# A change to a kernel

A Trainium2 kernel in raw Bass. Each change is traced through the code before it is run; then its result is given, and at the end why.

## The inputs

From the reference program:

~~~python
D_MODEL = 1024
BATCH = 1
SEQ = 1024
DEPTH = 1
EPS = 1e-6
CONV_DIM = 512
CONV_WIDTH = 31
NSA_HEADS = 8
NSA_KV_HEADS = 2
HEAD_DIM = 64
NSA_GROUP = NSA_HEADS // NSA_KV_HEADS
NSA_Q_DIM = NSA_HEADS * HEAD_DIM
NSA_KV_DIM = NSA_KV_HEADS * HEAD_DIM
CMP_LEN = 32
CMP_STRIDE = 16
CMP_HIDDEN = 128
SEL_BLOCK = 64
SEL_TOPK = 16
WINDOW = 512
Q_BLOCK = 128
FORCE_SCORE = 1e4
LRU_DIM = 512
LRU_HEADS = 8
LRU_BLOCK = LRU_DIM // LRU_HEADS
LRU_CONV_WIDTH = 4
LRU_C = 8.0
FFN_DIM = ((-(-8 * D_MODEL // 3)) + 255) // 256 * 256
IN_SIZES = [2 * CONV_DIM, NSA_Q_DIM, 6 * NSA_KV_DIM, 3 * NSA_HEADS, LRU_DIM, LRU_DIM]
IN_DIM = sum(IN_SIZES)
IN_SPLITS = [int(v) for v in np.cumsum(IN_SIZES)[:-1]]
N_BRANCH = 3
kernel_name = "hybrid_conv_nsa_rglru_adaln"
~~~

The reference program's inputs, by name, type and shape:

~~~text
x: float32 [1, 1024, 1024]
c: float32 [1, 1024]
w_mod: float32 [1, 1024, 6144]
b_mod: float32 [1, 6144]
norm_mix: float32 [1, 1024]
norm_ffn: float32 [1, 1024]
w_in: float32 [1, 1024, 3352]
conv_w_dw: float32 [1, 31, 512]
conv_b_dw: float32 [1, 512]
conv_ln_g: float32 [1, 512]
conv_ln_b: float32 [1, 512]
conv_w_out: float32 [1, 512, 1024]
nsa_pe_k: float32 [1, 32, 64]
nsa_w_ck1: float32 [1, 2048, 128]
nsa_w_ck2: float32 [1, 128, 64]
nsa_pe_v: float32 [1, 32, 64]
nsa_w_cv1: float32 [1, 2048, 128]
nsa_w_cv2: float32 [1, 128, 64]
nsa_w_out: float32 [1, 512, 1024]
lru_w_conv: float32 [1, 4, 512]
lru_b_conv: float32 [1, 512]
lru_w_a: float32 [1, 8, 64, 64]
lru_b_a: float32 [1, 512]
lru_w_x: float32 [1, 8, 64, 64]
lru_b_x: float32 [1, 512]
lru_lam: float32 [1, 512]
lru_w_out: float32 [1, 512, 1024]
w_merge: float32 [1, 1024, 3072]
b_merge: float32 [1, 3072]
w_out: float32 [1, 1024, 1024]
w_ffn_in: float32 [1, 1024, 5632]
w_ffn_out: float32 [1, 2816, 1024]
final_norm: float32 [1024]
~~~

## The kernel

This version passes the check below. Parts that the changes do not touch are left out, as marked.

~~~python
from contextlib import ExitStack
import numpy as np
import concourse.bass as bass
from concourse import mybir
F32 = mybir.dt.float32
F32R = mybir.dt.float32r
ALU = mybir.AluOpType
ACT = mybir.ActivationFunctionType
AX = mybir.AxisListType
P = 128
S = 1024
D = 1024
KT = D // P
TT = S // P
HW = 512
EPS = 1e-6
CONV = 512
CC = CONV // P
TAPS = 31
LTAPS = 4
HD = 64
HEADS = 8
CMP_LEN, CMP_STRIDE = 32, 16
NCMP = (S - CMP_LEN) // CMP_STRIDE + 1
# ... lines 25 to 28 left out
SLOPES = [2.0 ** (-8.0 * (h + 1) / HEADS) for h in range(HEADS)]
ROWS = {}
_n = 0
for _name, _len in (("b_mod", 48), ("norm_mix", 8), ("norm_ffn", 8), ("conv_b_dw", 4), ("conv_ln_g", 4),
                    ("conv_ln_b", 4), ("lru_b_conv", 4), ("lru_b_a", 4), ("lru_b_x", 4), ("lru_lam", 4),
                    ("b_merge", 24), ("c", 8)):
    ROWS[_name] = (_n, _len)
    _n += _len
NROWS = _n
LX, LG, QQ, KS_, KW_ = 0, 4, 8, 12, 13
KC_, VC_, VS_, VW_, GA_ = 0, 1, 2, 3, 4
NUX = 14
# ... lines 41 to 43 left out
def build(nc, t, out):
    ctx = ExitStack()
    with ctx:
        base = 16512
        def at(name, shape, dt, kb):
            return nc.alloc_sbuf_tensor_at(name, shape, dt, offset=base + int(kb * KB))
        def sem(name):
            return ctx.enter_context(nc.semaphore(name))
        PS = ctx.enter_context(nc.psum_tensor("PS", [P, 8, HW], F32))
        HH = at("HH", [P, KT, S], F32R, 0)
        HL = at("HL", [P, KT, S], F32R, 32)
        CV = at("CV", [P, CC + 1, S], F32, 64)
        UX = at("UX", [P, NUX, S], F32, 84)
# ... lines 57 to 60 left out
        WM = at("WM", [P, 4, 2 * D], F32, 116)
        ACC0 = at("ACC0", [P, 2 * D], F32, 196)
        HT = at("HT", [P, 2, HW], F32, 190)
        STK = at("STK", [P, 3, P], F32, 194)
        JUNK = at("JUNK", [P, D], F32, 64)
        MP = at("MP", [P, 2, D], F32, 178)
        ACC = at("ACC", [P, D], F32, 186)
# ... lines 68 to 77 left out
        VC = at("VC", [P, P], F32, 149)
        BC = at("BC", [P, TT, NCMP], F32, 149.5)
        BS = at("BS", [P, S], F32, 151.5)
        BW = at("BW", [P, WIN + P], F32, 155.5)
        PB = at("PB", [P, 2, 1728], F32, 178)
        QS = at("QS", [P, S], F32, 191.5)
# ... lines 84 to 90 stand in the diff
        MB = at("MB", [P, 4, S], F32, 178)
        XR = at("XR", [P, S], F32, 152)
        RA = at("RA", [P, S], F32, 194)
        RI = at("RI", [P, S], F32, 198)
        SQ = at("SQ", [P, CC, HW], F32, 194)
        RS = at("RS", [P, 2, HW], F32, 152)
# ... lines 97 to 99 left out
        WOR = at("WOR", [P, 2, 4, HW], F32, 116)
        WOH = [at("WOH0", [P, KT, HW], F32R, 84), at("WOH1", [P, KT, HW], F32R, 132)]
        WOL = [at("WOL0", [P, KT, HW], F32R, 100), at("WOL1", [P, KT, HW], F32R, 180)]
        X1 = at("X1", [P, TT, D], F32, 148)
        XN = at("XN", [P, 4, D], F32, 64)
        HT2 = at("HT2", [P, 2, HW], F32, 80)
# ... lines 106 to 112 left out
        FH = at("FH", [P, 2, S], F32R, 140)
        FL = at("FL", [P, 2, S], F32R, 180)
        SA = at("SA", [P, 2, HW], F32, 188)
        FT = at("FT", [P, 2, HW], F32, 192)
        FNB = at("FNB", [P, D], F32, 64)
        CO = 204.0
        IDENT = at("IDENT", [P, P], F32, CO)
        ONES = at("ONES", [P, P], F32, CO + 0.5)
        COLS = at("COLS", [P, NROWS], F32, CO + 1.0)
        CW = at("CW", [P, CC, TAPS], F32, CO + 1.5)
        LCW = at("LCW", [P, CC, LTAPS], F32, CO + 2.0)
# ... lines 124 to 129 stand in the diff
        GSC, GSH = sm(24, 8), sm(32, 8)
        SPT = [sm(40 + 4 * i, 4) for i in range(6)]
        SP8, NSP8 = sm(64, 4), sm(68, 4)
        ROWOK = sm(72, 1)
        CB = sm(73, 4)
        SLOPE, NSLOPE, QSC = sm(77, 2), sm(98, 2), sm(79, 1)
        NM = [sm(80, 3), sm(83, 3)]
# ... lines 137 to 139 left out
        def col(name, i=0, n=1):
            a = ROWS[name][0] + i
            return COLS[:, a:a + n]
# ... lines 143 to 166 left out
        att_q, att_qsc, att_sc, att_mx, att_ex, att_tg, att_ev, att_pg, att_oo = (
            sem("att_" + n) for n in ("q", "qsc", "sc", "mx", "ex", "tg", "ev", "pg", "oo"))
        att_step, gated, glu_done, conv_steps = sem("att_step"), sem("gated"), sem("glu_done"), sem("conv_steps")
# ... lines 170 to 172 left out
        ln_sum, ln_cent, ln_sq, ln_var, ln_rec, ln_rstd, ln_norm, y_conv_ready = (
            sem("ln_" + n) for n in ("sum", "cent", "sq", "var", "rec", "rstd", "norm", "y"))
        wb_loaded = [sem("wb_loaded0"), sem("wb_loaded1")]
        y_mm, y_used, sum_done, lru_step = sem("y_mm"), sem("y_used"), sem("sum_done"), sem("lru_step")
# ... lines 177 to 182 left out
        f_gate, f_prod, f_hi, f_lo = (sem("f_" + n) for n in ("gate", "prod", "hi", "lo"))
        o_mm, o_added = sem("o_mm"), sem("o_added")
        fn_loaded, rows_ready, out_stored = sem("fn_loaded"), sem("rows_ready"), sem("out_stored")
        def products(pe, bank, w, wl, slot, half, r, a=0, e=3 * KT):
            for n in range(a, e):
                wt, h = ((w, HH), (w, HL), (wl, HH))[n // KT]
                k = n % KT
                last = pe.matmul(PS[:, bank, :], wt[:, slot, k, :], h[:, k, half * HW:(half + 1) * HW],
# ... lines 191 to 193 left out
        def gate(eng, s, value):
            eng.wait_ge(s, value)
            eng.sem_inc(gated, 1)
        class Chain:
            def __init__(c, eng, s, base=0):
                c.eng, c.s, c.base, c.n = eng, s, base, 0
            def link(c, ins):
                c.n += 1
                ins.then_inc(c.s, 1)
                c.eng.wait_ge(c.s, c.base + c.n)
        STEPS = [(qi, g) for qi in reversed(range(TT)) for g in range(2)]
        NST = len(STEPS)
        def tiles(qi):
            lo = max(0, qi - WIN // P)
            return [(0, k, P * k) for k in range(qi + 1)] + \
                   [(1, k, S + P * (k - lo)) for k in range(lo, qi + 1)] + [(2, 0, S + WIN + P)]
# ... lines 210 to 212 left out
        for u in range(NST):
            GI.append(list(range(ng, ng + NGR[u])))
            TI.append(list(range(nt, nt + NGR[u])))
            ng, nt = ng + NGR[u], nt + NGR[u]
            if u % 2 == 0 and u:
                OI[u - 1] = nt
                nt += 1
# ... lines 220 to 230 stand in the diff
        w_mod = t["w_mod"][0].rearrange("(k p) n -> k p n", p=P)
        x_t = t["x"][0].rearrange("(t p) d -> p t d", p=P)
        KV = 2 * CONV + HEADS * HD
        LCOL = KV + 6 * P + 3 * HEADS
        CHUNKS = [(KV, KC_), (KV + P, VC_), (KV + 3 * P, VS_), (KV + 5 * P, VW_), (KV + 6 * P, GA_), (KV + 2 * P, KS_),
                  (KV + 4 * P, KW_)] + [(None, QQ + j) for j in range(4)]
# ... lines 237 to 240 left out
        def _(sp):
            for name, (a, n) in ROWS.items():
                src = t[name] if name == "c" else t[name][0:1, :]
                sp.dma_start(STK[a:a + n, 0, :], src.rearrange("a (r p) -> (a r) p", p=P)).then_inc(stack_loaded, 16)
            for c in range(CC):
                sp.dma_start(STK[TAPS * c:TAPS * (c + 1), 1, :], t["conv_w_dw"][0, :, c * P:(c + 1) * P]).then_inc(stack_loaded, 16)
# ... lines 247 to 253 left out
            def load_first(i):
# ... lines 255 to 257 left out
                if c0 is None:
                    for g in range(2):
                        a = 2 * CONV + g * 4 * HD + (u - QQ) * HD
# ... lines 261 to 284 left out
            with sp.Fori(0, 4) as j:
                for q, c0 in enumerate((0, CONV, LCOL, LCOL + CONV)):
                    sp.wait_ge(r1.lo, LOOPED * j + FIRST + q)
                    sp.dma_start(WR[:], w_in[:, :, bass.ds(j * P + c0, P)]).then_inc(r1.loaded[0], 16)
# ... lines 289 to 291 left out
            def load_gate_chunk(br, c, s_):
                gate(sp, r1.lo, 2 * c + (8 * br + s_ + 27))
                sp.dma_start(WR[:], wm[:, :, bass.ds(c * P + (s_ * 4 * P + (1, 2, 0)[br] * D), P)]).then_inc(r1.loaded[0], 16)
            def load_output_chunk(br, c, s_, first=False):
                if not first:
                    gate(sp, y_mm, 2 * c + (8 * br + s_ - 1))
                cols = bass.ds(c * P + s_ * 4 * P, P)
                if br == 0:
                    for g in range(2):
                        sp.dma_start(WB[g * HD:(g + 1) * HD, s_], wg[g, :, :, cols]).then_inc(wb_loaded[s_], 16)
                else:
                    sp.dma_start(WB[:, s_], wy[br][:, :, cols]).then_inc(wb_loaded[s_], 16)
            def load_merge(br, c):
                for s_ in range(2):
                    load_gate_chunk(br, c, s_)
                    load_output_chunk(br, c, s_)
            def load_wax(c, first=False):
# ... lines 309 to 312 left out
                for a, w in enumerate((t["lru_w_a"], t["lru_w_x"])):
                    for i in range(2):
                        src = w[0, bass.ds(2 * c + i, 1)].rearrange("a i j -> (a i) j")
                        sp.dma_start(WAX[i * HD:(i + 1) * HD, a, i * HD:(i + 1) * HD], src).then_inc(wax_loaded, 16)
# ... lines 317 to 331 left out
            def load_wo(q):
                sp.dma_start(WOR[:, q % 2], wo[:, 4 * (q % 2):4 * (q % 2) + 4, (q // 2) * HW:(q // 2 + 1) * HW]).then_inc(wo_loaded[q % 2], 16)
# ... lines 334 to 347 left out
            def load_ffn(m, first):
                for q in range(4):
                    if not (first and q < 2):
                        gate(sp, r3.lo, 4 * m + q - 1)
                    sp.dma_start(WR3[:, q % 2], wfi[:, :, bass.ds((2 * m + q // 2) * P + (q % 2) * FFN, P)]).then_inc(r3.loaded[q % 2], 16)
                    if q == 1:
# ... lines 354 to 357 left out
                        sp.dma_start(WFR[:], wfo[bass.ds(m, 1), :, :, :].rearrange("a p f n -> p (a f) n")).then_inc(wf_loaded, 16)
# ... lines 359 to 369 left out
        def _(pool):
# ... lines 371 to 374 left out
            for g in range(2):
                pool.memset(SLOPE[:, g:g + 1], SLOPES[4 * g]).then_inc(const_set, 1)
                pool.memset(NSLOPE[:, g:g + 1], -SLOPES[4 * g]).then_inc(const_set, 1)
            for g in range(2):
                pool.wait_ge(const_set, 6 + g)
                pool.memset(QSC[g * HD:(g + 1) * HD, :], HD ** -0.5 / SLOPES[4 * g]).then_inc(const_set, 1)
# ... lines 381 to 408 left out
            def scale(m):
                pool.wait_ge(wf_loaded, 16 * m + 16)
                pool.tensor_tensor(WFR[:], WFR[:], G2B[:].unsqueeze(1).to_broadcast([P, 2, D]), ALU.mult).then_inc(wf_scaled, 1)
# ... lines 412 to 432 left out
        def _(act):
            def stats(src, f, half, junk, waits):
                for i in range(4 * half, 4 * half + 4):
# ... lines 436 to 438 left out
                    act.activation(junk[:], src[:, i, :], ACT.Square, accum_out=SSQ[:, i:i + 1]).then_inc(f.square, 1)
                act.wait_ge(f.recip, half + 1)
                act.activation(RSTD[:, 4 * half:4 * half + 4], RTMP[:, 4 * half:4 * half + 4], ACT.Sqrt).then_inc(f.rstd, 1)
            def form(f, half, scale, shift, ht):
                for b in range(8 * half, 8 * half + 8):
# ... lines 444 to 447 left out
                    act.activation(ht[:, b % 2, :], PS[:, 4 + b % 4, :], ACT.Identity,
                                   bias=shift[:, k:k + 1], scale=scale[:, k:k + 1]).then_inc(f.plain, 1)
# ... lines 450 to 454 left out
            def hi(i, slot, loaded):
                act.wait_ge(r1.loaded[0], loaded)
                act.activation(WH[:, slot], WR[:], ACT.Copy).then_inc(r1.hi, 1)
            def put(i, dst, bank, func=ACT.Copy):
                for half in range(2):
                    act.wait_ge(r1.mm, 2 * i + 1 + half)
                    act.activation(dst[:, half * HW:(half + 1) * HW], PS[:, bank + half, :], func).then_inc(r1.out, 1)
# ... lines 462 to 464 left out
            def hidden(a):
                act.wait_ge(cmp_mm, a + 1)
                ch.link(act.activation(CB[:, a:a + 1], PS[:, 7, 0:1], ACT.Copy))
# ... lines 468 to 478 left out
            for i in range(FIRST):
                put(i, UX[:, CHUNKS[i][1], :], 2 * (i % 2))
                hi(i + 2, i % 2, LANDS[i + 2] if i + 2 < FIRST else 16 * (i + 3) + EXTRA)
                if i == 5:
                    for b in range(4):
                        act.wait_ge(vt_turned, b + 1)
                        act.activation(V[:, 4 * (b % 2):4 * (b % 2) + 4, b // 2, :], PS[:, 4 + b, :].rearrange("p (t f) -> p t f", t=4),
                                       ACT.Copy).then_inc(v_ready, 1)
# ... lines 487 to 489 left out
                    act.activation(gates[:, :, 0:2], logits[:, :, 1:3], ACT.Sigmoid).then_inc(v_ready, 1)
                    act.activation(gates[:, :, 2:3], logits[:, :, 0:1], ACT.Sigmoid).then_inc(v_ready, 1)
# ... lines 492 to 494 left out
                if i == 7:
                    act.wait_ge(cmp2_mm, 1)
                    act.activation(KC[:, 0:NCMP], PS[:, 5, 0:NCMP], ACT.Copy).then_inc(kvc_ready, 1)
# ... lines 498 to 501 left out
            act.activation(VC[0:NCMP, :], PS[0:NCMP, 5, 0:P], ACT.Copy).then_inc(kvc_ready, 1)
            act.wait_ge(r1.out, 2 * FIRST)
            act.wait_ge(const_set, 10)
            act.activation(QS[:], UX[:, QQ, :], ACT.Copy, scale=QSC).then_inc(att_q, 1)
            act.wait_ge(att_q, 1)
            with act.Fori(0, 4) as j:
                def exps(u):
                    qi, g = STEPS[u]
                    b, K, Kw = u % 2, P * (qi + 1), P * (min(qi, WIN // P) + 1)
                    act.wait_ge(att_mx, NST * j + u + 1)
                    for n, (a, e) in enumerate(((0, K), (S, S + Kw), (S + WIN + P, S + WIN + P + NCMP))):
                        act.activation(PB[:, b, a:e], PB[:, b, a:e], ACT.Exp, bias=NM[b][:, n:n + 1], scale=SLOPE[:, g:g + 1],
                                       accum_out=DEN[b][:, n:n + 1]).then_inc(att_ex, 1)
                def evac(u):
                    qi, g = STEPS[u]
                    n = len(tiles(qi))
                    for k in range(NGR[u]):
# ... lines 519 to 522 left out
                        act.activation(PT[:, GI[u][k] % 2, 0:m, :], PS[:, 4 + TI[u][k] % 2, 0:m * P].rearrange("p (a b) -> p a b", b=P),
                                       ACT.Copy).then_inc(att_ev, 1)
                def put_o(u):
                    qi = STEPS[u][0]
                    gate(act, att_tg, nt * j + OI[u] + 1)
                    act.activation(UX[:, bass.ds(j + QQ, 1), qi * P:(qi + 1) * P], PS[:, 4 + OI[u] % 2, 0:P], ACT.Copy).then_inc(att_ev, 1)
                def put_half(h):
                    q, half = h // 2, h % 2
                    if q == 1 and half == 0:
                        act.wait_ge(glu_done, 2 * j + 1)
                    if q == 3 and half == 0:
                        act.wait_ge(glu_done, 2 * j + 3)
                    cols = slice(half * HW, (half + 1) * HW)
                    dst = (CV[:, bass.ds(j + 1, 1), cols], SG[:, half, :], UX[:, bass.ds(j + LX, 1), cols], UX[:, bass.ds(j + LG, 1), cols])[q]
                    gate(act, r1.mm, 8 * j + (2 * FIRST + h + 1))
# ... lines 538 to 559 stand in the diff
                name_at = (1, 2, 0)[br] * KT + 4 * s_ + ROWS["b_merge"][0]
                bias = COLS[:, bass.ds(c + name_at, 1)]
                for half in range(2):
# ... lines 563 to 569 stand in the diff
            act.wait_ge(lam_abs, 1)
            act.activation(SPT[2], SPT[1], ACT.Exp, scale=-1.0).then_inc(lam_exp, 1)
            def lru(c, first=False):
                sig(0, c, 0, first)
                gate(act, lru_r, c + 1)
                ba, bx = ROWS["lru_b_a"][0], ROWS["lru_b_x"][0]
                act.activation(RA[:], PS[:, 6:8, :], ACT.Sigmoid, bias=COLS[:, bass.ds(c + ba, 1)]).then_inc(lru_rr, 1)
                gate(act, lru_i, c + 1)
                act.activation(RI[:], PS[:, 6:8, :], ACT.Sigmoid, bias=COLS[:, bass.ds(c + bx, 1)]).then_inc(lru_ab, 1)
                x0 = UX[:, bass.ds(c + LX, 1), :]
                act.activation(x0, RA[:], ACT.Tanh, scale=SP8[:, bass.ds(c, 1)]).then_inc(lru_ab, 1)
                gate(act, lru_ab, 3 * c + 2)
                act.activation(RA[:], RA[:], ACT.Exp, scale=NSP8[:, bass.ds(c, 1)]).then_inc(lru_ab, 1)
                lg = UX[:, bass.ds(c + LG, 1), :]
                act.activation(lg, lg, ACT.Gelu_apprx_tanh).then_inc(lru_gelu, 1)
                gate(act, lru_v, c + 1)
                act.activation(x0, x0, ACT.Sqrt).then_inc(lru_sq, 1)
                sig(0, c, 1)
            act.wait_ge(lru_x, 1)
# ... lines 589 to 594 stand in the diff
                act.wait_ge(ln_cent, half + 1)
                if half:
                    act.wait_ge(ln_var, 1)
                act.activation(SQ[:], CV[:, 0:CC, cols], ACT.Square).then_inc(ln_sq, 1)
            sig(1, 0, 1)
            for half in range(2):
                act.wait_ge(ln_rec, half + 1)
                act.activation(RS[:, half, :], RS[:, half, :], ACT.Sqrt).then_inc(ln_rstd, 1)
            with act.Fori(1, 4) as c:
                sig(1, c, 0)
                sig(1, c, 1)
            for c in range(CC):
                act.wait_ge(ln_norm, 2)
                act.activation(CV[:, c, :], CV[:, c, :], ACT.Silu, bias=col("conv_ln_b", c),
                               scale=col("conv_ln_g", c)).then_inc(y_conv_ready, 1)
            def wo_hi_part(q):
                act.wait_ge(wo_scaled, q + 1)
                act.activation(WOH[q // 2][:, 4 * (q % 2):4 * (q % 2) + 4, :], WOR[:, q % 2], ACT.Copy).then_inc(wo_hi, 1)
# ... lines 613 to 616 left out
            with act.Fori(1, 3) as c:
                sig(2, c, 0)
                sig(2, c, 1)
            for s_ in range(2):
                sig(2, 3, s_)
            act.wait_ge(y_mm, 24)
            act.wait_ge(sum_done, 32)
            for k in range(KT):
                m = (MA, MB)[k // 4][:, k % 4, :]
                act.activation(HH[:, k, :], m, ACT.Copy).then_inc(m_hi, 1)
# ... lines 627 to 629 left out
            def ffn_hi(slot, loaded, mm=None):
# ... lines 631 to 633 left out
                act.activation(WH3[:, slot], WR3[:, slot], ACT.Copy).then_inc(r3.hi, 1)
# ... lines 635 to 640 left out
            def ffn(m, first, last):
                for fi in range(2):
                    for half in range(2):
                        act.wait_ge(r3.mm, 8 * m + 4 * fi + half + 1)
                        if not (first and fi == 0):
# ... lines 646 to 651 left out
                    if not first:
                        act.wait_ge(o_mm, 16 * m)
                    act.activation(FH[:, fi, :], FT[:].rearrange("p a b -> p (a b)"), ACT.Copy).then_inc(f_hi, 1)
                    if fi == 0:
                        act.wait_ge(wf_scaled, m + 1)
                        act.activation(WFH[:], WFR[:], ACT.Copy).then_inc(wf_hi, 1)
            ffn(0, True, False)
            with act.Fori(1, FP - 1) as m:
# ... lines 660 to 664 left out
        def _(pe):
            pe.wait_ge(stack_loaded, 16 * (len(ROWS) + 2 * CC))
            pe.wait_ge(const_set, 9)
            pe.transpose(PS[:, 0, 0:NROWS], STK[0:NROWS, 0, :], IDENT[0:NROWS, 0:NROWS])
            pe.transpose(PS[:, 1, 0:CC * TAPS], STK[0:CC * TAPS, 1, :], IDENT[0:CC * TAPS, 0:CC * TAPS])
            pe.transpose(PS[:, 2, 0:CC * LTAPS], STK[0:CC * LTAPS, 2, :], IDENT[0:CC * LTAPS, 0:CC * LTAPS]).then_inc(stack_t, 1)
            def turn(src, f, half, at0, blocks=range(KT)):
# ... lines 672 to 711 left out
            for i in range(FIRST):
# ... lines 713 to 725 left out
                if i == 5:
# ... lines 727 to 735 left out
                    for tok in range(TT):
                        last = pe.transpose(PS[:, 4, tok * n:(tok + 1) * n], UX[0:n, GA_, tok * P:(tok + 1) * P], IDENT[0:n, 0:n])
# ... lines 738 to 749 left out
            with pe.Fori(0, 4) as j:
                def scores(u):
                    qi, g = STEPS[u]
                    rows = slice(g * HD, (g + 1) * HD)
                    q = QS[rows, qi * P:(qi + 1) * P]
                    K, Kw = P * (qi + 1), P * (min(qi, WIN // P) + 1)
                    if u:
                        pe.wait_ge(att_mx, NST * j + u)
                    for b, (a, e) in enumerate(((0, min(K, HW)), (HW, K))):
                        if e > a:
                            pe.matmul(PS[:, b, 0:e - a], q, UX[rows, KS_, a:e], start=True, stop=True)
                    for b, (a, e) in enumerate(((K - Kw, K - Kw + min(Kw, HW)), (K - Kw + HW, K))):
                        if e > a:
                            pe.matmul(PS[:, 2 + b, 0:e - a], q, UX[rows, KW_, a:e], start=True, stop=True)
                    pe.matmul(PS[:, 3, P:P + NCMP], q, KC[rows, 0:NCMP], start=True, stop=True).then_inc(att_sc, 1)
                def beside(h, a, e):
                    q, half = h // 2, h % 2
                    if a == 0:
                        pe.wait_ge(r1.out, 8 * j + (2 * FIRST + h))
                        pe.wait_ge(r1.lo, LOOPED * j + (FIRST + q + 1))
                    products(pe, 7, WH, WL, (FIRST + q) % 2, half, r1, a, e)
                def turn_p(u, k):
                    qi, g = STEPS[u]
                    if TI[u][k] >= 2:
                        gate(pe, att_ev, nt * j + TI[u][k] - 1)
                    for i, (br, kt, a) in enumerate(tiles(qi)[4 * k:4 * k + 4]):
                        m = NCMP if br == 2 else P
                        last = pe.transpose(PS[0:m, 4 + TI[u][k] % 2, i * P:(i + 1) * P], PB[:, u % 2, a:a + m], IDENT[:])
                    last.then_inc(att_tg, 1)
                def turn_o(u):
                    pe.wait_ge(att_ev, nt * j + OI[u] - 1)
                    pe.wait_ge(att_oo, NST * j + u + 1)
                    pe.transpose(PS[:, 4 + OI[u] % 2, 0:P], OT[:, STEPS[u][0] % 2, :], IDENT[:]).then_inc(att_tg, 1)
                def pv(u, k):
                    qi, g = STEPS[u]
                    pe.wait_ge(att_ev, nt * j + TI[u][k] + 1)
                    if u and k == 0:
                        pe.wait_ge(att_oo, NST * j + u)
                    ts = tiles(qi)
                    for n in range(4 * k, min(4 * k + 4, len(ts))):
                        br, kt, a = ts[n]
                        m = NCMP if br == 2 else P
                        v = VC[0:m, g * HD:(g + 1) * HD] if br == 2 else V[:, kt, br, g * HD:(g + 1) * HD]
                        last = pe.matmul(PS[:, 6, br * HD:(br + 1) * HD], PT[0:m, GI[u][k] % 2, n - 4 * k, :], v,
                                         start=(n == 0 or ts[n - 1][0] != br), stop=(n + 1 == len(ts) or ts[n + 1][0] != br))
                    last.then_inc(att_pg, 1)
                pe.wait_ge(att_q, j + 1)
                scores(0)
                beside(0, 0, 3 * KT)
                for u in range(NST):
                    h, a, e = BESIDE[u]
                    mid = (a + e) // 2
                    if u < NST - 1:
                        scores(u + 1)
                    beside(h, a, mid)
                    pe.wait_ge(att_ex, 3 * NST * j + 3 * u + 3)
                    turn_p(u, 0)
                    if NGR[u] > 1:
                        turn_p(u, 1)
                    beside(h, mid, e)
                    for k in range(NGR[u]):
                        pv(u, k)
                        if k + 2 < NGR[u]:
# ... lines 813 to 819 stand in the diff
            Y = [[UX[:, QQ + k, :] for k in range(CC)], [UX[:, LG + k, :] for k in range(CC)], [CV[:, k, :] for k in range(CC)]]
            def merge(br, c, s_, between=None, first=False):
                e = 2 * c + (8 * br + s_)
                slot = (27 + s_) % 2
                pe.wait_ge(r1.lo, e + 28)
                pe.wait_ge(r1.out, 2 * e + 52)
# ... lines 826 to 829 left out
                pe.wait_ge(wb_loaded[s_], (32 * c + 32, 16 * c + 144, 16 * c + 208)[br])
                if not first:
                    pe.wait_ge(y_used, 2 * e)
                for half in range(2):
                    for k in range(CC):
                        last = pe.matmul(PS[:, 4 + half, :], WB[:, s_, k, :], Y[br][k][:, half * HW:(half + 1) * HW],
                                         start=(k == 0), stop=(k == CC - 1))
                last.then_inc(y_mm, 1)
            def lru_products(a, c):
                for half in range(2):
                    last = pe.matmul(PS[:, 6 + half, :], WAX[:, a, :], XR[:, half * HW:(half + 1) * HW], start=True, stop=True)
                last.then_inc((lru_r, lru_i)[a], 1)
            def lru(c, first=False):
                def r_part():
                    pe.wait_ge(wax_loaded, 64 * c + 64)
                    pe.wait_ge(lru_x, c + 1)
                    if not first:
                        pe.wait_ge(lru_ab, 3 * c)
                    lru_products(0, c)
                merge(0, c, 0, r_part, first)
                pe.wait_ge(lru_rr, c + 1)
                lru_products(1, c)
                merge(0, c, 1)
            lru(0, True)
            with pe.Fori(1, 4) as c:
# ... lines 855 to 860 stand in the diff
                    last.then_inc(ln_sum, 1)
            def ln_vars(half):
                pe.wait_ge(ln_sq, half + 1)
                for c in range(CC):
                    last = pe.matmul(PS[:, 6 + half, :], ONES[:], SQ[:, c, :], start=(c == 0), stop=(c == CC - 1))
                last.then_inc(ln_var, 1)
            pe.wait_ge(y_lru_ready, CC)
# ... lines 868 to 871 left out
            with pe.Fori(1, 4) as c:
# ... lines 873 to 882 left out
            pe.wait_ge(y_conv_ready, CC)
            with pe.Fori(0, 4) as c:
# ... lines 885 to 908 left out
            def out_mm(m):
                pe.wait_ge(f_lo, 2 * m + 2)
                pe.wait_ge(wf_lo, m + 1)
                for tok in range(TT):
                    rows = slice(tok * P, (tok + 1) * P)
                    for nh in range(2):
# ... lines 915 to 918 left out
                        for h, w in ((FH, WFH), (FH, WFL), (FL, WFH)):
                            for fi in range(2):
                                last = pe.matmul(PS[:, 4 + i % 4, :], h[:, fi, rows], w[:, fi, nh * HW:(nh + 1) * HW],
# ... lines 922 to 924 left out
            def ffn(m, first):
                for q in range(4):
                    pe.wait_ge(r3.lo, 4 * m + q + 1)
                    if not (first and q < 2):
# ... lines 929 to 931 left out
                    if q == 1 and not first:
# ... lines 933 to 935 left out
            with pe.Fori(1, FP) as m:
# ... lines 937 to 939 left out
        def _(dve):
# ... lines 941 to 948 left out
            def mod0(k):
                dve.wait_ge(wm_loaded[k % 4], 16 * (k // 4 + 1))
                if k == 0:
                    ins = dve.tensor_scalar(ACC0[:], WM[:, 0, :], ccol[:, 0:1], None, ALU.mult)
                else:
                    dve.wait_ge(wm_used, k)
                    ins = dve.scalar_tensor_tensor(ACC0[:], WM[:, k % 4, :], ccol[:, k:k + 1], ACC0[:], ALU.mult, ALU.add)
                ins.then_inc(wm_used, 1)
            def rstd(f, half):
                a = slice(4 * half, 4 * half + 4)
                dve.wait_ge(f.square, 4 * half + 4)
                link(dve.tensor_scalar(RTMP[:, a], SSQ[:, a], 1.0 / D, EPS, ALU.mult, ALU.add))
                dve.reciprocal(RTMP[:, a], RTMP[:, a]).then_inc(f.recip, 1)
                dve.wait_ge(f.rstd, half + 1)
            def split(f, half0, ht):
                for b in range(8 * half0, 8 * half0 + 8):
                    half, k = b // KT, b % KT
                    cols = slice(half * HW, (half + 1) * HW)
                    dve.wait_ge(f.plain, b + 1)
                    dve.tensor_copy(HH[:, k, cols], ht[:, b % 2, :]).then_inc(f.hi, 1)
                    dve.wait_ge(f.hi, b + 1)
                    dve.tensor_tensor(HL[:, k, cols], ht[:, b % 2, :], HH[:, k, cols].bitcast(F32), ALU.subtract).then_inc(f.ready, 1)
# ... lines 971 to 981 left out
            link(dve.tensor_tensor(MODC[:, 0:16], PS[:, 3, 0:16], col("b_mod", 0, 16), ALU.add))
            dve.tensor_copy(GSH, MODC[:, 0:8]).then_inc(mod_ready, 1)
            dve.scalar_tensor_tensor(GSC, MODC[:, 8:16], 1.0, col("norm_mix", 0, 8), ALU.add, ALU.mult).then_inc(mod_ready, 1)
            split(f1, 0, HT)
            split(f1, 1, HT)
            def mod(m):
                for k in range(KT):
                    dve.wait_ge(mp_loaded[k % 2], 64 * m + 16 * (k // 2 + 1))
                    if k == 0:
                        if m:
                            dve.wait_ge(mod_mm, m)
                        ins = dve.tensor_scalar(ACC[:], MP[:, 0, :], ccol[:, 0:1], None, ALU.mult)
                    else:
                        dve.wait_ge(mp_used, KT * m + k)
                        ins = dve.scalar_tensor_tensor(ACC[:], MP[:, k % 2, :], ccol[:, k:k + 1], ACC[:], ALU.mult, ALU.add)
                    ins.then_inc(mp_used, 1)
            def modc(m):
                dve.wait_ge(mod_mm, m + 1)
                dve.tensor_tensor(MODC[:, 8 * m + 16:8 * m + 24], PS[:, 4, 0:8], col("b_mod", 8 * m + 16, 8), ALU.add).then_inc(modc_done, 1)
            def stage(a):
# ... lines 1002 to 1006 left out
                for g in range(2):
                    rows = slice(g * HD, (g + 1) * HD)
                    src = UX[rows, KC_ + a, :].rearrange("p (c l o) -> p o l c", o=2, l=nl // 2)
                    for o, dst in ((g, ST2[rows, g]), (1 - g, ST[rows])):
                        for h in range(2):
                            ls = slice(h * nl // 2, (h + 1) * nl // 2)
                            ins = dve.tensor_copy(dst[:, ls, :], src[:, o, :, h:h + NCMP])
                        ins.then_inc(st_ready, 1)
# ... lines 1015 to 1019 left out
            stage(0)
            mod(3)
            modc(3)
            lam = col("lru_lam", 0, 4)
            link(dve.tensor_scalar(SPT[0], lam, -1.0, None, ALU.mult))
            dve.tensor_tensor(SPT[1], lam, SPT[0], ALU.max).then_inc(lam_abs, 1)
# ... lines 1026 to 1032 stand in the diff
                    b, K, Kw = u % 2, P * (qi + 1), P * (min(qi, WIN // P) + 1)
                    if u >= 2:
                        dve.wait_ge(att_tg, nt * j + TI[u - 2][-1] + 1)
                    gate(dve, att_sc, NST * j + u + 1)
                    flat = PS[:].rearrange("p b n -> p (b n)")
                    for n, (o, s_, bias) in enumerate((
                            (PB[:, b, 0:K], flat[:, 0:K], BS[:, S - K:S]),
                            (PB[:, b, S:S + Kw], flat[:, 2 * HW:2 * HW + Kw], BW[:, WIN + P - Kw:WIN + P]),
                            (PB[:, b, S + WIN + P:S + WIN + P + NCMP], PS[:, 3, P:P + NCMP], BC[:, qi, :]))):
                        ins = dve.tensor_tensor_reduce(o, s_, bias, 1.0, -3e38, ALU.add, ALU.max, NM[b][:, n:n + 1])
                    ch.link(ins)
                    dve.tensor_scalar(NM[b], NM[b], NSLOPE[:, g:g + 1], None, ALU.mult).then_inc(att_mx, 1)
                def outputs(u):
                    qi, g = STEPS[u]
                    r = RR[u % 2]
                    dve.wait_ge(att_ex, 3 * NST * j + 3 * u + 3)
                    ch.link(dve.reciprocal(r, DEN[u % 2]))
                    ch.link(dve.tensor_tensor(r, r, GT[:, qi, bass.ds(3 * j + 12 * g, 3)], ALU.mult))
# ... lines 1051 to 1056 left out
                    ch.link(dve.tensor_scalar(o, PS[:, 6, 0:HD], r[:, 0:1], None, ALU.mult))
                    ch.link(dve.scalar_tensor_tensor(o, PS[:, 6, HD:2 * HD], r[:, 1:2], o, ALU.mult, ALU.add))
                    dve.scalar_tensor_tensor(o, PS[:, 6, 2 * HD:3 * HD], r[:, 2:3], o, ALU.mult, ALU.add).then_inc(att_oo, 1)
                def glu():
                    for half in range(2):
                        v = CV[:, bass.ds(j + 1, 1), half * HW:(half + 1) * HW]
# ... lines 1063 to 1094 stand in the diff
            link(dve.reciprocal(z, z))
            link(dve.tensor_tensor(z, z, e, ALU.mult))
            link(dve.tensor_tensor(z2, z, z, ALU.mult))
            link(dve.tensor_scalar(p, z2, 1.0 / 19, None, ALU.mult))
            for n in range(17, 1, -2):
                link(dve.scalar_tensor_tensor(p, p, 1.0 / n, z2, ALU.add, ALU.mult))
            link(dve.scalar_tensor_tensor(p, p, 1.0, z, ALU.add, ALU.mult))
            link(dve.tensor_scalar(z, SPT[0], 0.0, None, ALU.max))
            link(dve.scalar_tensor_tensor(p, p, 2.0, z, ALU.mult, ALU.add))
            dve.tensor_scalar(NSP8, p, -8.0, None, ALU.mult)
            link(dve.tensor_scalar(SP8, p, 8.0, None, ALU.mult))
            def add_branch(br, c, s_):
                e = 2 * c + (8 * br + s_)
                for half in range(2):
                    cols = slice(half * HW, (half + 1) * HW)
                    dst = (MA, MB)[s_][:, bass.ds(c, 1), cols]
                    ps = PS[:, 4 + half:5 + half, :]
# ... lines 1112 to 1120 stand in the diff
                        dve.wait_ge(sum_done, 2 * e + (half + 1 - 16))
            N_LRU = 8
            def lru(c):
                ch = Chain(dve, lru_step, N_LRU * c)
                x0 = UX[:, bass.ds(c + LX, 1), :]
                xr, ri, ra = XR[:].unsqueeze(1), RI[:].unsqueeze(1), RA[:].unsqueeze(1)
                lb = ROWS["lru_b_conv"][0]
                def w(n):
                    return LCW[:, bass.ds(c, 1), n].rearrange("p a -> p a")
                ch.link(dve.tensor_scalar(xr, x0, w(3), COLS[:, bass.ds(c + lb, 1)], ALU.mult, ALU.add))
                for sh in range(1, LTAPS):
                    ins = dve.scalar_tensor_tensor(xr[:, :, sh:S], x0[:, :, 0:S - sh], w(3 - sh), xr[:, :, sh:S], ALU.mult, ALU.add)
                    if sh < LTAPS - 1:
                        ch.link(ins)
                    else:
                        ins.then_inc(lru_x, 1)
                        dve.wait_ge(lru_x, c + 1)
                add_branch(0, c, 0)
                dve.wait_ge(lru_ab, 3 * c + 3)
                ch.link(dve.tensor_tensor(RI[:], RI[:], XR[:], ALU.mult))
                ch.link(dve.tensor_tensor(XR[:], RA[:], RA[:], ALU.mult))
                dve.scalar_tensor_tensor(x0, xr, 1.0, x0, ALU.add, ALU.mult).then_inc(lru_v, 1)
                dve.wait_ge(lru_sq, c + 1)
                ch.link(dve.tensor_tensor(ri, ri, x0, ALU.mult))
                ch.link(dve.tensor_tensor_scan(XR[:], RA[:], RI[:], 0.0, ALU.mult, ALU.add))
                lg = UX[:, bass.ds(c + LG, 1), :]
                dve.wait_ge(lru_gelu, c + 1)
                ch.link(dve.tensor_tensor(lg, lg, xr, ALU.mult))
# ... lines 1149 to 1156 stand in the diff
                cols = slice(half * HW, (half + 1) * HW)
                dve.wait_ge(ln_sum, half + 1)
                dve.scalar_tensor_tensor(CV[:, 0:CC, cols], over_c(PS[:, 6 + half, :]), -1.0 / CONV, CV[:, 0:CC, cols],
                                         ALU.mult, ALU.add).then_inc(ln_cent, 1)
            add_branch(1, 0, 0)
            add_branch(1, 0, 1)
            for half in range(2):
                dve.wait_ge(ln_var, half + 1)
                link(dve.tensor_scalar(RS[:, half, :], PS[:, 6 + half, :], 1.0 / CONV, EPS, ALU.mult, ALU.add))
                dve.reciprocal(RS[:, half, :], RS[:, half, :]).then_inc(ln_rec, 1)
            for half in range(2):
                cols = slice(half * HW, (half + 1) * HW)
                dve.wait_ge(ln_rstd, half + 1)
                dve.tensor_tensor(CV[:, 0:CC, cols], CV[:, 0:CC, cols], over_c(RS[:, half, :]), ALU.mult).then_inc(ln_norm, 1)
            with dve.Fori(1, 4) as c:
# ... lines 1172 to 1182 left out
            link(dve.scalar_tensor_tensor(GSC2, MODC[:, 32:40], 1.0, col("norm_ffn", 0, 8), ALU.add, ALU.mult))
            def scale_wo(q):
                dve.wait_ge(wo_loaded[q % 2], 16 * (q // 2) + 16)
                g = G1B[:, (q // 2) * HW:(q // 2 + 1) * HW].unsqueeze(1).to_broadcast([P, 4, HW])
# ... lines 1187 to 1198 left out
            with dve.Fori(1, 4) as c:
# ... lines 1200 to 1208 left out
            def add_out(i):
                tok, cols = i % TT, slice((i // TT) * HW, (i // TT + 1) * HW)
                dve.wait_ge(wo_mm, i + 1)
                dve.wait_ge(x1_loaded[tok // 2], 16)
                dve.tensor_tensor(X1[:, tok, cols], X1[:, tok, cols], PS[:, i % 4, :], ALU.add).then_inc(x1_done, 1)
# ... lines 1214 to 1227 left out
            def product(m, fi, first):
                for half in range(2):
                    dve.wait_ge(f_gate, 4 * m + 2 * fi + half + 1)
                    dve.wait_ge(r3.mm, 8 * m + 4 * fi + 3 + half)
                    if not (first and fi == 0):
                        dve.wait_ge(f_lo, 2 * m + fi)
                    dve.tensor_tensor(FT[:, half, :], SA[:, half, :], PS[:, 2 + half, :], ALU.mult).then_inc(f_prod, 1)
            def add_ffn(m):
                for i in range(16):
                    tok, cols = i // 2, slice((i % 2) * HW, (i % 2 + 1) * HW)
                    dve.wait_ge(o_mm, 16 * m + i + 1)
                    dve.tensor_tensor(X1[:, tok, cols], X1[:, tok, cols], PS[:, 4 + i % 4, :], ALU.add).then_inc(o_added, 1)
# ... lines 1240 to 1269 left out
~~~

## The check

Each version is built for the chip and then run in the instruction-level simulator with its race detector on. The run must end, and the outputs must be finite and agree with the reference within bounds. A version can fail by a data race, a semaphore race, a deadlock, NaN or inf, wrong values, a read of memory that it has not written, or a refusal by the build. The simulator fills memory that was never written with NaN and refuses most reads of bytes that still belong to an earlier tile.

## Change 1, to the kernel above

~~~diff
--- before.py
+++ after.py
@@ -84,7 +84,8 @@
         OT = at("OT", [P, 2, P], F32, 195.5)
         PT = at("PT", [P, 2, 4, P], F32, 196.5)
         SG = at("SG", [P, 2, HW], F32, 112)
-        GM = at("GM", [P, S], F32, 80)
+        GMS = at("GMS", [P, S], F32, 80)
+        GMH = [at("GMH0", [P, HW], F32, 156), at("GMH1", [P, HW], F32, 202)]
         WB = at("WB", [P, 2, CC, P], F32, 148)
         YT = at("YT", [P, HW], F32, 156)
         MA = at("MA", [P, 4, S], F32, 132)
@@ -124,6 +125,8 @@
         MODC = at("MODC", [P, 48], F32, CO + 2.0625)
         SM = at("SM", [P, 128], F32, CO + 2.25)
         WAX = at("WAX", [P, 2, P], F32, CO + 2.78125)
+        def gm(br, half):
+            return GMH[half][:] if br == 0 else GMS[:, half * HW:(half + 1) * HW]
         def sm(a, n):
             return SM[:, a:a + n]
         SSQ, RSTD, RTMP = sm(0, 8), sm(8, 8), sm(16, 8)
@@ -220,11 +223,14 @@
         OI[NST - 1] = nt
         nt += 1
         assert ng % 2 == 0 and nt % 2 == 0
-        BESIDE = [(1 + u // 2, 12 * (u % 2), 12 * (u % 2) + 12) for u in range(12)] + [(7, 6 * v, 6 * v + 6) for v in range(4)]
+        BESIDE = [(1 + u // 3, 8 * (u % 3), 8 * (u % 3) + 8) for u in range(6)] + \
+                 [(3 + v // 2, 12 * (v % 2), 12 * (v % 2) + 12) for v in range(8)] + [(7, 0, 6), (7, 6, 12)]
+        TAIL = ((12, 18), (18, 24))
         ENDS = {u: h for u, (h, a, e) in enumerate(BESIDE) if e == 3 * KT}
+        GLU_AT = 9
         LINKS = 5 * NST + 2 + 2
-        TAPS_AT = {u: n for u, n in zip(range(7, NST), (4, 4, 4, 4, 3, 3, 3, 3, 3))}
-        assert sum(TAPS_AT.values()) == TAPS
+        NEAR = 2 * (NST - GLU_AT - 1)
+        FAR_AT = [(u * (TAPS - NEAR) // (GLU_AT + 1) + NEAR, (u + 1) * (TAPS - NEAR) // (GLU_AT + 1) + NEAR) for u in range(GLU_AT + 1)]
         for h in range(HEADS):
             assert SLOPES[h] == 2.0 ** round(np.log2(SLOPES[h]))
         w_in = t["w_in"][0].rearrange("(k p) n -> p k n", p=P)
@@ -538,22 +544,25 @@
                     act.activation(dst, PS[:, 7, :], ACT.Sigmoid if q == 1 else ACT.Copy).then_inc(r1.out, 1)
                     if half:
                         hi(None, (FIRST + q) % 2, 64 * j + (16 * (FIRST + q + 3) + EXTRA))
+                def next_queries():
+                    act.activation(QSC, QSC, ACT.Copy, scale=SLOPES[0] / SLOPES[1]).then_inc(att_qsc, 1)
+                    act.wait_ge(att_sc, NST * j + NST)
+                    gate(act, att_qsc, j + 1)
+                    act.activation(QS[:], UX[:, bass.ds(j + QQ + 1, 1), :], ACT.Copy, scale=QSC).then_inc(att_q, 1)
                 put_half(0)
                 exps(0)
                 for u in range(NST):
-                    if u and u - 1 in ENDS:
+                    if u - 1 in ENDS:
                         put_half(ENDS[u - 1])
+                    if u == NST - 1:
+                        next_queries()
                     evac(u)
                     if u - 1 in OI:
                         put_o(u - 1)
                     if u < NST - 1:
                         exps(u + 1)
+                put_o(NST - 1)
                 put_half(7)
-                put_o(NST - 1)
-                act.activation(QSC, QSC, ACT.Copy, scale=SLOPES[0] / SLOPES[1]).then_inc(att_qsc, 1)
-                act.wait_ge(att_sc, NST * j + NST)
-                gate(act, att_qsc, j + 1)
-                act.activation(QS[:], UX[:, bass.ds(j + QQ + 1, 1), :], ACT.Copy, scale=QSC).then_inc(att_q, 1)
                 act.wait_ge(att_q, j + 2)
             def sig(br, c, s_, first=False):
                 e = 2 * c + (8 * br + s_)
@@ -563,7 +572,7 @@
                     if not first:
                         act.wait_ge(y_used, 2 * e + half - 1)
                     gate(act, r1.mm, 2 * e + (54 + half + 1))
-                    act.activation(GM[:, half * HW:(half + 1) * HW], PS[:, 2 * ((27 + s_) % 2) + half, :], ACT.Sigmoid,
+                    act.activation(gm(br, half), PS[:, 2 * ((27 + s_) % 2) + half, :], ACT.Sigmoid,
                                    bias=bias).then_inc(r1.out, 1)
                 if not (br == 2 and isinstance(c, int) and c == 3):
                     hi(None, (27 + s_) % 2, 16 * e + (16 * 30 + EXTRA))
@@ -589,6 +598,7 @@
             lru(0, True)
             with act.Fori(1, 4) as c:
                 lru(c)
+            act.wait_ge(conv_steps, CC * TAPS)
             sig(1, 0, 0)
             for half in range(2):
                 cols = slice(half * HW, (half + 1) * HW)
@@ -813,7 +823,9 @@
                             turn_p(u, k + 2)
                     if u - 1 in OI:
                         turn_o(u - 1)
+                beside(7, *TAIL[0])
                 turn_o(NST - 1)
+                beside(7, *TAIL[1])
                 pe.wait_ge(att_mx, NST * j + NST)
                 pe.wait_ge(att_ev, nt * j + nt)
                 pe.wait_ge(att_oo, NST * j + NST)
@@ -855,6 +867,7 @@
                 lru(c)
             def ln_sums():
                 pe.wait_ge(lru_ab, 12)
+                pe.wait_ge(conv_steps, CC * TAPS)
                 for half in range(2):
                     for c in range(CC):
                         last = pe.matmul(PS[:, 6 + half, :], ONES[:], CV[:, c, half * HW:(half + 1) * HW], start=(c == 0), stop=(c == CC - 1))
@@ -1026,7 +1039,17 @@
             stage(1)
             dve.sem_inc(glu_done, 1)
             dve.wait_ge(table_made, 7)
-            with dve.Fori(0, 4) as j:
+            def tap(c, shift, first=False):
+                w = CW[:, bass.ds(c, 1), TAPS - 1 - shift].rearrange("p a -> p a")
+                res, src = CV[:, bass.ds(c, 1), shift:S], CV[:, bass.ds(c + 1, 1), 0:S - shift]
+                if not first:
+                    dve.wait_ge(conv_steps, TAPS * c + shift)
+                if shift == 0:
+                    ins = dve.tensor_scalar(res, src, w, COLS[:, bass.ds(c + ROWS["conv_b_dw"][0], 1)], ALU.mult, ALU.add)
+                else:
+                    ins = dve.scalar_tensor_tensor(res, src, w, res, ALU.mult, ALU.add)
+                ins.then_inc(conv_steps, 1)
+            def pair(j, first):
                 ch = Chain(dve, att_step, LINKS * j)
                 def maxima(u):
                     qi, g = STEPS[u]
@@ -1063,32 +1086,26 @@
                         dve.wait_ge(r1.out, 8 * j + (2 * FIRST + 3 + half))
                         dve.tensor_tensor(v, v, SG[:, half, :].unsqueeze(1), ALU.mult).then_inc(glu_done, 1)
                     dve.wait_ge(glu_done, 2 * j + 3)
-                def taps(a, e):
-                    cb = ROWS["conv_b_dw"][0]
-                    for shift in range(a, e):
-                        w = CW[:, bass.ds(j, 1), TAPS - 1 - shift].rearrange("p a -> p a")
-                        res, src = CV[:, bass.ds(j, 1), shift:S], CV[:, bass.ds(j + 1, 1), 0:S - shift]
-                        if shift == 0:
-                            ins = dve.tensor_scalar(res, src, w, COLS[:, bass.ds(j + cb, 1)], ALU.mult, ALU.add)
-                        else:
-                            dve.wait_ge(conv_steps, TAPS * j + shift)
-                            ins = dve.scalar_tensor_tensor(res, src, w, res, ALU.mult, ALU.add)
-                        ins.then_inc(conv_steps, 1)
                 maxima(0)
-                done = 0
                 for u in range(NST):
                     if u < NST - 1:
                         maxima(u + 1)
-                    if u == 6:
+                    if u <= GLU_AT and not first:
+                        for shift in range(*FAR_AT[u]):
+                            tap(j - 1, shift)
+                    if u == GLU_AT:
                         glu()
-                    if u in TAPS_AT:
-                        taps(done, done + TAPS_AT[u])
-                        done += TAPS_AT[u]
+                    if u > GLU_AT:
+                        for shift in range(2 * (u - GLU_AT - 1), 2 * (u - GLU_AT)):
+                            tap(j, shift, first and shift == 0)
                     outputs(u)
-                dve.wait_ge(conv_steps, TAPS * j + TAPS)
+                dve.wait_ge(conv_steps, TAPS * j + NEAR)
                 ch.link(dve.tensor_scalar(SLOPE, SLOPE, SLOPES[1] / SLOPES[0], None, ALU.mult))
                 ch.link(dve.tensor_scalar(NSLOPE, NSLOPE, SLOPES[1] / SLOPES[0], None, ALU.mult))
                 assert ch.n == LINKS
+            pair(0, True)
+            with dve.Fori(1, 4) as j:
+                pair(j, False)
             dve.wait_ge(lam_exp, 1)
             e, z, z2, p = SPT[2], SPT[3], SPT[4], SPT[5]
             link(dve.tensor_scalar(z, e, 2.0, None, ALU.add))
@@ -1112,9 +1129,9 @@
                     dve.wait_ge(r1.out, 2 * e + (54 + half + 1))
                     dve.wait_ge(y_mm, e + 1)
                     if br == 0:
-                        dve.tensor_tensor(dst, GM[:, cols].unsqueeze(1), ps, ALU.mult).then_inc(y_used, 1)
+                        dve.tensor_tensor(dst, gm(br, half).unsqueeze(1), ps, ALU.mult).then_inc(y_used, 1)
                     else:
-                        dve.tensor_tensor(YT[:].unsqueeze(1), GM[:, cols].unsqueeze(1), ps, ALU.mult).then_inc(y_used, 1)
+                        dve.tensor_tensor(YT[:].unsqueeze(1), gm(br, half).unsqueeze(1), ps, ALU.mult).then_inc(y_used, 1)
                         dve.wait_ge(y_used, 2 * e + half + 1)
                         ins = dve.tensor_tensor(dst, dst, YT[:].unsqueeze(1), ALU.add)
                         ins.then_inc(sum_done, 1)
@@ -1149,8 +1166,14 @@
                 dve.sem_inc(y_lru_ready, 1)
                 add_branch(0, c, 1)
                 assert ch.n == N_LRU
-            with dve.Fori(0, 4) as c:
+            lru(0)
+            for shift in range(NEAR, NEAR + 10):
+                tap(CC - 1, shift)
+            with dve.Fori(1, 4) as c:
                 lru(c)
+            for shift in range(NEAR + 10, TAPS):
+                tap(CC - 1, shift)
+            dve.wait_ge(conv_steps, CC * TAPS)
             def over_c(ap):
                 return ap.unsqueeze(1).to_broadcast([P, CC, HW])
             for half in range(2):
~~~

### Trace

1. The diff in order.
   - `GM` becomes `GMS` (80 KB) plus `GMH0` (156) and `GMH1` (202), chosen by `gm(br, half)`.
   - `BESIDE` is re-cut; `TAIL`, `GLU_AT`, `NEAR` and `FAR_AT` are new, and `TAPS_AT` goes.
   - Scalar queue: `next_queries()` moves to trip 15, `put_o(NST - 1)` moves before `put_half(7)`, `sig` writes `gm(...)`, and a `conv_steps` wait precedes `sig(1, 0, 0)`.
   - Tensor queue: two tail pieces of product 7 go around `turn_o(NST - 1)`, and `ln_sums` waits on `conv_steps`.
   - Vector queue: `tap`; the loop body becomes `pair`, with pair 0 peeled; `glu` at u=9; `add_branch` reads `gm`; `lru(0)` is peeled; taps of channel 3 go between and after the lru trips.

2. Space of the new names. `GMH0` covers 156–158, the same bytes as `YT` and inside `BW` (155.5 + 2.5 = 158). `GMH1` covers 202–204: `RI` ends at 202, `SQ` at 202, `PT` at 200.5, and `IDENT` starts at 204. Two left-out stretches declare further buffers; the printed ones leave 202–204 free in the lru phase. Does a sigmoid overwrite `BW` while maxima still read it? The scalar queue does `act.wait_ge(lru_x, 1)` before `lru(0, True)`, and that increment comes from the vector `lru(0)` after all pairs, whose links have been waited on. Ordered.

3. Reuse of `gm` halves. The write at (e, half) waits `y_used` ≥ 2e+half-1; the read of the same half at e-1 is increment 2(e-1)+half+1, the same number. For e=1, half 0 this is 1; for e=7, half 1 it is 14. `YT`, sharing `GMH0`, is first written at e=8 after `r1.out` ≥ 71; the sigmoid producing that waited `y_used` ≥ 15, which is the read of `GMH0` at e=7. Closed by that chain. Shapes: `GMH[half][:].unsqueeze(1)` is [P,1,512], matching `ps`.

4. Why `GM` moved: CV is five slots from 64 to 84, so slot 4 is 80–84, the source of channel 3's taps, now read during lru. Does `GMS` clobber it? Its first write is `sig(1, 0, 0)`, after `act.wait_ge(conv_steps, CC * TAPS)`, i.e. 124. Branch 0 never uses `GMS`. The count reaches 124 only when all taps are complete.

5. Tap counts. `NEAR` = 2·(16-9-1) = 12. `FAR_AT` runs u·19//10+12: u=0 gives (12,13), u=1 (13,15), u=9 (29,31), total 19. Pair 0 does shifts 0..11, count 12. Pair 1 at u=0 does `tap(0, 12)` waiting 12, ends shift 30 at u=9 (count 31), then `tap(1, 0)` waits 31; it ends at 43, matching 31·1+12. Pair 3 ends at 105. After `lru(0)`, `tap(3, 12)` waits 93+12 = 105; shifts 12..21 and then 22..30 bring it to 124. All numbers meet.

6. CV hazards. `tap(j, 0)` overwrites CV[j], the source of channel j-1. It waits 31j, so all far taps have completed. The scalar copy for q=0 in pair j writes CV[j+1], while far taps then touch CV[j-1] and CV[j] only. `tap(j, 0)` reads CV[j+1] after `glu` waited `glu_done` 2j+3. `tap(0, 0)` without a wait has no earlier tap to follow. No overlap remains.

7. Product schedule. h=1 takes u 0–2, h=2 u 3–5, h=3 u 6–7, h=4 8–9, h=5 10–11, h=6 12–13, h=7 pieces 0–6 and 6–12 at 14–15, then 12–18 and 18–24. Every h covers 0..24 once. `ENDS` = {2:1, 5:2, 7:3, 9:4, 11:5, 13:6}; `put_half(7)` stays explicit. At u=0, `-1 in ENDS` is false. The line placing `r1.mm` is left out, but split ranges were already cut this way. The tail resumes bank 7 after a transpose into bank 4 or 5; the Trainium skill makes a `first_mm` clear local to its bank, so the partial sum in bank 7 keeps its bits.

8. Can `glu` at u=9 stall the loop? It waits for `put_half(3)`'s sigmoid, which the scalar queue issues at u=8 after h=3 ends on the tensor queue at u=7. `pv(9)` needs outputs(8) only, so nothing upstream needs outputs(9). `put_half(6)` at u=14 needs `glu_done` 2j+3, set at u=9. At u=14 the first piece of h=7 waits for `put_half(6)`, which follows exps(14), whose maxima ran on the vector queue at u=13. `SG` also shares UX slot 7, written by q=3 at j=3; the 2j+3 wait still precedes it. No cycle.

9. `next_queries` at u=15: it waits `att_sc` 16j+16, from scores(15), issued by the tensor queue at its u=14 before anything that needs evac(15). `QS` is overwritten only after those matmuls finish; the next reader waits `att_q` ≥ j+2, the value this copy raises it to. `QSC` in place: its earlier reader was waited on through `att_q`. The source UX[QQ+j+1] differs from the slot `put_o` writes. At j=3 slot 12 is `KS_`, a harmless written read.

10. End of a pair. The tensor queue issues tail, `turn_o(15)` (waits `att_oo` 16j+16), tail, then waits `att_ev` nt·j+nt. The scalar queue does `put_o(15)`, which needs only `turn_o`, then `put_half(7)`, which needs the second tail. The vector queue ends outputs(15) without either. `SLOPE` is changed after outputs(15) waited on all of `att_ex`. The next `beside(0)` waits `r1.out` for eight halves, so bank 7 is drained.

11. lru with integer 0 on the vector queue: `bass.ds(0, 1)` forms already occur in `add_branch(1, 0, 0)`; Chain base 0, then 8c. `ln_sums` waits 124 on the tensor queue; the vector queue reaches it with no need of `ln_sum`. The scalar wait for 124 comes after `sig(0, 3, 1)`, so the vector lru(3) is not starved. CW and COLS stay intact above 204 KB.

12. Weighing. No printed line yields a race, a cycle or a bad count. The riskiest new access is slot 4 of CV read by late taps while gates are being written; `GMH` for branch 0 and the scalar wait on `conv_steps` 124 close it. The remaining doubt is an undisclosed buffer at 202–204 KB. The forecast is that the version passes.

Verdict before the run: it passes the check (chance of passing: 85 in 100).

### Result

The version passed the check.

## Why change 1 passed

A near version read memory that it had not written, or went out of bounds:

~~~text
RuntimeError: Attempt to read data for sbuf tensor CV_51 (id: 8) accessed memory that's potentially conflicting with
  - GM_83 (line 49, 
~~~

From that version to this one:

~~~diff
--- before.py
+++ after.py
@@ -85,5 +85,6 @@
         PT = at("PT", [P, 2, 4, P], F32, 196.5)
         SG = at("SG", [P, 2, HW], F32, 112)
-        GM = at("GM", [P, S], F32, 80)
+        GMS = at("GMS", [P, S], F32, 80)
+        GMH = [at("GMH0", [P, HW], F32, 156), at("GMH1", [P, HW], F32, 202)]
         WB = at("WB", [P, 2, CC, P], F32, 148)
         YT = at("YT", [P, HW], F32, 156)
@@ -125,4 +126,6 @@
         SM = at("SM", [P, 128], F32, CO + 2.25)
         WAX = at("WAX", [P, 2, P], F32, CO + 2.78125)
+        def gm(br, half):
+            return GMH[half][:] if br == 0 else GMS[:, half * HW:(half + 1) * HW]
         def sm(a, n):
             return SM[:, a:a + n]
@@ -570,5 +573,5 @@
                         act.wait_ge(y_used, 2 * e + half - 1)
                     gate(act, r1.mm, 2 * e + (54 + half + 1))
-                    act.activation(GM[:, half * HW:(half + 1) * HW], PS[:, 2 * ((27 + s_) % 2) + half, :], ACT.Sigmoid,
+                    act.activation(gm(br, half), PS[:, 2 * ((27 + s_) % 2) + half, :], ACT.Sigmoid,
                                    bias=bias).then_inc(r1.out, 1)
                 if not (br == 2 and isinstance(c, int) and c == 3):
@@ -596,4 +599,5 @@
             with act.Fori(1, 4) as c:
                 lru(c)
+            act.wait_ge(conv_steps, CC * TAPS)
             sig(1, 0, 0)
             for half in range(2):
@@ -1126,7 +1130,7 @@
                     dve.wait_ge(y_mm, e + 1)
                     if br == 0:
-                        dve.tensor_tensor(dst, GM[:, cols].unsqueeze(1), ps, ALU.mult).then_inc(y_used, 1)
+                        dve.tensor_tensor(dst, gm(br, half).unsqueeze(1), ps, ALU.mult).then_inc(y_used, 1)
                     else:
-                        dve.tensor_tensor(YT[:].unsqueeze(1), GM[:, cols].unsqueeze(1), ps, ALU.mult).then_inc(y_used, 1)
+                        dve.tensor_tensor(YT[:].unsqueeze(1), gm(br, half).unsqueeze(1), ps, ALU.mult).then_inc(y_used, 1)
                         dve.wait_ge(y_used, 2 * e + half + 1)
                         ins = dve.tensor_tensor(dst, dst, YT[:].unsqueeze(1), ALU.add)
~~~

The change moves nineteen of channel 3's taps past the attention loop. `lru(0)` is followed by `for shift in range(NEAR, NEAR + 10)`, and the rest run after the lru loop. Their source is `CV[:, bass.ds(c + 1, 1), 0:S - shift]` with c = 3, so slot 4 of `CV`, which lies at 64 + 16 = 80 KB up to 84 KB.

In the near version the gate buffer was `GM` at 80 KB. The branch-0 sigmoids wrote it during the lru phase, while those taps were still to read slot 4. The message names exactly this pair, a read of `CV` against `GM`.

In this version branch 0 writes `GMH0` (156 KB) and `GMH1` (202 KB). The buffer at 80 KB, now `GMS`, is first written by `sig(1, 0, 0)`, behind `act.wait_ge(conv_steps, CC * TAPS)`, 4 · 31 = 124, which all taps must complete to reach. The rule comes from the message and the addresses in the code: the simulator refuses most reads, under the old name, of bytes that still belong to another name that took them over.

The kernel before the change also had `GM` at 80 KB. There `dve.wait_ge(conv_steps, TAPS * j + TAPS)` ended each pair with all its taps done, before any lru.

On a chip. No chip run of this version is shown, and a pass in the simulator leaves that open.

The trace in hindsight. Step 4 decided it: slot 4 at 80 to 84 KB, branch 0 kept off it, and the wait for 124 before `sig(1, 0, 0)`. Step 5's counts recompute: 12, 31, 43, 105, 124.

Step 8 is false in "outputs(8) only": `pv` at trip 9 waits `att_oo` of 16j + 9, that is outputs 0 to 8, but also `att_ev`. The conclusion of no cycle stands.

Steps 2 and 12 left a doubt over an undisclosed buffer at 202 to 204 KB; the pass settles it for the simulator. Step 7 rested on the left-out `r1.mm` line and step 2 on left-out declarations. Step 2's count of two such stretches is not borne out: four are marked among the buffer declarations (lines 57 to 60, 68 to 77, 97 to 99 and 106 to 112).

To carry over. When work is moved later past a phase boundary, list the bytes it still reads and check every buffer of the next phase placed at those addresses for a wait on that work's completion before its first write.
